# A change to a kernel

A Trainium2 kernel in Tile. Each change is traced through the code before it is run; then its result is given, and at the end why.

## The inputs

From the reference program:

~~~python
D_MODEL = 2048
BATCH = 1
SEQ = 512
DEPTH = 1
D_MIX = D_MODEL
POOL_WIDTH = D_MIX // 2
SSM_WIDTH = D_MIX - POOL_WIDTH
POOL_WINDOWS = (2, 4, 8, 16)
N_POOL_GROUPS = len(POOL_WINDOWS)
POOL_GROUP = POOL_WIDTH // N_POOL_GROUPS
SSM_GROUP = 16
N_SSM_GROUPS = SSM_WIDTH // SSM_GROUP
SSM_STATE = 64
PLE_DIM = 256
EPS = 1e-6
DT_MIN = 1e-3
DT_MAX = 1e-1
A_RE_MAX = -1e-4
HEAD_DIM = 128
N_HEADS_TOTAL = D_MODEL // HEAD_DIM
N_HEADS_A = N_HEADS_TOTAL // 2
N_HEADS_B = N_HEADS_TOTAL - N_HEADS_A
DIFF_QK_DIM = HEAD_DIM // 2
WIDTH_A = N_HEADS_A * HEAD_DIM
WIDTH_B = N_HEADS_B * HEAD_DIM
MIX_WIDTH = WIDTH_A + WIDTH_B
IN_PROJ_WIDTH = 3 * WIDTH_A + 3 * WIDTH_B
DILATED_PATTERNS = ((128, 1), (512, 4), (2048, 16))
D_FF = -(-8 * D_MODEL // (3 * 256)) * 256
ROPE_THETA = 10000.0
RMS_EPS = 1e-6
Q_BLOCK = 128
_drawn_inputs = setup_inputs
def setup_inputs(seed=0):
    out = dict(first_inputs(seed))
    for name, value in second_inputs(seed + 1).items():
        if name != "x":
            out[name + "_2"] = value
    return out
def setup_inputs(seed=0):
    import zlib
    import numpy as np
    out = dict(_drawn_inputs(seed))
    spreads = {}
    factors = {'norm_gain': 5.49,
     'pool_scale': 8.0,
     'a_re': 64.0,
     'a_im': 41.984,
     'log_dt': 42.064,
     'b_re': 59.024,
     'b_im': 59.128,
     'c_re': 59.432,
     'c_im': 58.4,
     'final_gain': 2.741,
     'g_pre_attn_2': 3.83,
     'g_out_a_2': 22.126,
     'lambda_k1_2': 4.821,
     'lambda_q2_2': 64.0,
     'lambda_k2_2': 64.0,
     'g_subln_b_2': 24.564,
     'g_post_attn_2': 10.019,
     'g_pre_ffn_2': 2.985,
     'g_post_ffn_2': 11.849,
     'w_ple_gate': 2.99}
    for name, (base, spread) in spreads.items():
        noise = np.random.default_rng([zlib.crc32(name.encode()), seed]).standard_normal(out[name].shape)
        drawn = base * np.exp(spread * noise) if base else spread * noise
        out[name] = __import__('jax').numpy.asarray(drawn.astype(out[name].dtype))
    for name, factor in factors.items():
        out[name] = (out[name] * factor).astype(out[name].dtype)
    return out
~~~

## The kernel

This version passes the check below. Parts that the changes do not touch are left out, as marked.

~~~python
import math
from contextlib import ExitStack
import numpy as np
import concourse.bass as bass
import concourse.tile as tile
from concourse import mybir
from concourse.masks import make_identity
F32 = mybir.dt.float32
F32R = mybir.dt.float32r
I32 = mybir.dt.int32
AF = mybir.ActivationFunctionType
ALU = mybir.AluOpType
MUL, ADD, SUB, MAX = ALU.mult, ALU.add, ALU.subtract, ALU.max
P = 128
S = 512
D = 2048
KT = D // P
DFF = 5632
# ... lines 19 to 21 left out
C2 = float(np.float32(np.round((2 * math.pi - C1) * 2.0**21) / 2.0**21))
C3 = float(np.float32(2 * math.pi - C1 - C2))
# ... lines 24 to 28 left out
class Kernel:
    def __init__(self, ctx, tc, a, out):
        self.tc, self.nc, self.a, self.out = tc, tc.nc, a, out
        pool = lambda name, **kw: ctx.enter_context(tc.tile_pool(name=name, **kw))
        self.cp = pool("cp", bufs=1)
# ... lines 34 to 51 stand in the diff
        wg = m("w_glu")
        for q in range(4):
            add([(wg, q * 256, 256), (wg, 1024 + q * 256, 256)], 0, 8)
        wp = self.a["w_pool"].rearrange("o g c d -> (o g) c d")
        for q in range(2):
            add([(wp[2 * q], 0, 256), (wp[2 * q + 1], 0, 256)], 0, 2)
        for g in range(4):
            add([(m("w_out"), g * S, S)])
        for g in range(4):
            add([(m("w_ple"), g * S, S)], 0, 2)
            add([(m("w_ple_gate"), g * S, S)])
        for g in (2, 3):
            add([(m("w_ple_gate"), g * S, S)])
        for n, (kind, b) in enumerate(self.BATCHES):
            if n == 3:
                add([(w2, 2048 + b * S, S)])
                for c in (b * S, b * S + 256):
                    add([(w2, c, 256), (w2, 1024 + c, 256)])
                continue
            for c in (0, 1024, 0, 1024, 2048)[2 * (n > 0):]:
                c += 3072 if kind == "b" else 0
                half = [(w2, c + b * 256, 256), (w2, c + 512 + b * 256, 256)]
                add(half if c in (3072, 4096) else [(w2, c + b * S, S)])
        order = [b * 4 + h + (8 if kind == "b" else 0) for kind, b in self.BATCHES for h in range(0, 4, 2)]
        for g in (0, 1, 2, 3, 2, 3):
# ... lines 77 to 94 stand in the diff
        steps = list(steps)
        self.sides.append([steps, max(len(steps) / ticks, least), 0])
        return self.sides[-1]
    def tick(self):
        for s in self.sides:
            s[2] += s[1]
            n = math.ceil(s[2] - 1e-9)
            for f in s[0][:n]:
                if f is not None:
                    f()
            s[0], s[2] = s[0][n:], s[2] - n
        self.sides = [s for s in self.sides if s[0]]
    def finish(self, s):
        for f in s[0]:
            if f is not None:
                f()
        s[0] = []
    @staticmethod
    def steps(g, n):
        def rest():
            for _ in g:
                pass
        return [lambda: next(g, None)] * (n - 1) + [rest]
    def name(self, s):
        self.n += 1
        return f"{s}_{self.n}"
    def pair(self, s):
        return self.t4p.tile([P, 2, S], F32R, tag="t4", name=self.name(s))
    def t4(self, s, shape, dt=F32):
        return self.t4p.tile(shape, dt, tag="t4", name=self.name(s))
    def t2(self, s, shape=(P, S)):
# ... lines 126 to 137 stand in the diff
        self.nc.vector.tensor_tensor(o, x, y, op=op)
    def ts(self, o, x, s1, op0, s2=None, op1=None):
        if op1 is None:
            self.nc.vector.tensor_scalar(o, x, s1, None, op0=op0)
        else:
            self.nc.vector.tensor_scalar(o, x, s1, s2, op0=op0, op1=op1)
    def stt(self, o, x, s, y, op0, op1):
        self.nc.vector.scalar_tensor_tensor(o, x, s, y, op0=op0, op1=op1)
    def act(self, o, x, f, **kw):
        self.nc.scalar.activation(o, x, f, **kw)
    def split(self, pr, src):
# ... lines 149 to 182 stand in the diff
        self.prefetch(self.at + 6, self.at + 3)
        self.at += 1
        return self.wts.pop(self.at - 1)
    def gemm(self, x, tok=False, ps=None, half=None, hook=None):
        nc = self.nc
        nk = len(x)
        ps = ps or [self.mm() for _ in range(4)]
        cs = slice(0, S) if half is None else slice(half * 256, half * 256 + 256)
        def dot(i, k, a, hi, lo):
            c = slice(i * P, i * P + P)
            for j, (wt, xi) in enumerate(((hi, 0), (hi, 1), (lo, 0))):
                fl = dict(start=(k == 0 and j == 0), stop=(k == nk - 1 and j == 2))
                if tok:
                    nc.tensor.matmul(ps[i], x[k][:, xi, c], wt[:, a, :], **fl)
                else:
                    nc.tensor.matmul(ps[i][:, cs], wt[:, a, c], x[k][:, xi, cs], **fl)
        for kp in range(0, nk, self.KP):
            hi, lo = self.piece()
            if nk == self.KP:
                for i in range(4):
                    for a in range(self.KP):
                        dot(i, a, a, hi, lo)
            for a in range(self.KP):
                if hook:
                    hook(kp + a)
                if nk > self.KP:
                    for i in range(4):
                        dot(i, kp + a, a, hi, lo)
                self.tick()
        return ps
# ... lines 213 to 216 left out
        for _ in range(3):
# ... lines 218 to 225 left out
    def rsq(self, ss, n, scale=1.0 / D):
# ... lines 227 to 229 left out
    def rows(self, dst, col, n):
        ps = self.aux("rows")
        for b in range(n):
            self.nc.tensor.transpose(ps[:, b * P:(b + 1) * P], col[:, b:b + 1].to_broadcast([P, P]), self.ident)
        self.nc.vector.tensor_copy(dst, ps[:, :n * P])
# ... lines 235 to 245 left out
        self.act(cs, t, AF.Sin, scale=-1.0, bias=self.halfpi[:shape[0]])
    def exp(self, o, x, shape, tag):
        n, r, p = (self.t2(f"{tag}{q}", shape) for q in "nrp")
        b = self.t2p.tile(list(shape), I32, tag="t2", name=self.name(tag))
# ... lines 250 to 256 left out
        for f in (720, 120, 24, 6, 2, 1):
            self.stt(p, p, 1.0 / f, r, ADD, MUL)
# ... lines 259 to 261 left out
    def setup(self):
        nc, a = self.nc, self.a
        self.ident = self.const("ident", [P, P])
        make_identity(nc, self.ident)
        self.ones = self.const("ones", [P, 1])
        nc.gpsimd.memset(self.ones, 1.0)
        self.halfpi = self.const("halfpi", [P, 1])
        nc.gpsimd.memset(self.halfpi, math.pi / 2)
        vecs = self.const("vecs", [P, sum(n for _, n in VECS)])
        nc.sync.dma_start(vecs, a["vecs"])
        self.act(self.const("warm", [P, 1]), self.halfpi, AF.Identity)
# ... lines 273 to 276 left out
    def load_x(self):
        self.xt = []
        for k in range(0, KT, 2):
            t = self.t4("x", [P, 2, S])
# ... lines 281 to 283 left out
            if k < 8:
                self.prefetch(k // 2 + 1, 0)
        self.X = [None] * KT
    def scale_x(self, k):
        raw, g = self.xt[k], self.cols["norm_gain"][:, k:k + 1]
        pr = self.X[k] = self.pair("X")
# ... lines 290 to 296 stand in the diff
        self.colsum(ps, self.ssx)
        yield
        r1 = self.rsq(ps[:, :4], 4)
        yield
        self.r1row = self.row("r1row")
        self.rows(self.r1row, r1, 4)
    def ssm_scalars(self):
        nc, a, c = self.nc, self.a, self.const
        G = 64
        w = self.t4("ssw", [P, 14, G])
        are, aim, dt, lam, mag, ang, sn, cs, den, nre, t = (w[:, i, :] for i in range(11))
        for h in range(2):
            nc.scalar.dma_start(w[h * 64:h * 64 + 64, 0:2, :], a["aT"].rearrange("i n g -> n i g"))
        nc.scalar.dma_start(dt, a["log_dt"].to_broadcast([P, G]))
        yield
        self.exp(dt, dt, [P, G], "edt")
        yield
        self.ts(lam, are, -1e-4, ALU.min)
        self.tt(mag, lam, dt, MUL)
        self.exp(mag, mag, [P, G], "emg")
        yield
# ... lines 318 to 324 stand in the diff
        self.tt(abr, mag, cs, MUL)
        self.tt(abi, mag, sn, MUL)
        self.tt(den, lam, lam, MUL)
        self.tt(t, aim, aim, MUL)
# ... lines 329 to 331 left out
        q = self.q = c("ssq", [P, 2, G])
# ... lines 333 to 340 left out
        self.tt(qi, qi, t, SUB)
        self.tt(qi, qi, den, MUL)
        tmp = self.t4("sstmp", [P, 2, 4, G])
        yield
        for i, n in ((7, 1), (6, 2), (4, 4)):
            src, dst = slice(8 - n, 8), slice(8 - 2 * n, 8 - n)
            br = pr[:, i:i + 1, :].to_broadcast([P, n, G])
            bi = pi[:, i:i + 1, :].to_broadcast([P, n, G])
            t0, t1 = tmp[:, 0, :n, :], tmp[:, 1, :n, :]
            self.tt(t0, pr[:, src, :], br, MUL)
            self.tt(t1, pi[:, src, :], bi, MUL)
            self.tt(pr[:, dst, :], t0, t1, SUB)
            self.tt(t0, pr[:, src, :], bi, MUL)
            self.tt(t1, pi[:, src, :], br, MUL)
            self.tt(pi[:, dst, :], t0, t1, ADD)
        self.pr, self.pi = pr, pi
# ... lines 357 to 363 left out
    def ssm_tables(self):
        nc, a, q = self.nc, self.a, self.q
        G, N, CH = 64, 64, 16
# ... lines 367 to 410 left out
    def ssm_in_steps(self, h):
        nc = self.nc
        if h == 0:
            self.XS = self.bigp.tile([P, 64, 2, 32], F32, tag="big", name="XS")
# ... lines 415 to 448 left out
        steps = [lambda: pw(0)]
# ... lines 450 to 474 left out
    def ssm_out_steps(self):
# ... lines 476 to 481 left out
        def prep(j, h):
            gs = slice(h * 32 + j * 8, h * 32 + j * 8 + 8)
            T = st["T"][h]
# ... lines 485 to 496 left out
        def mm(j, h, g4):
            hp = slice(h * 64, h * 64 + 64)
            T, o, sx = st["T"][h], st["o", j, h], st["sx", j, h]
            ps = self.aux("mm")
            for gg in range(4):
                g = g4 * 4 + gg
                out = ps[hp, gg * P:(gg + 1) * P]
                nc.tensor.matmul(out, self.U[j][:, h, g, :], T[:, :, g, :], start=True, stop=False)
                nc.tensor.matmul(out, sx[:, g, :], o[:, g].rearrange("p i c -> p (i c)"), start=False, stop=True)
            nc.scalar.copy(st["yv", j][hp, :, g4 * 64:(g4 + 1) * 64].rearrange("p i (g c) -> p g i c", g=4),
                           ps[hp, :].rearrange("p (g i c) -> p g i c", g=4, i=8))
        def fin(j, s2):
            if s2 == 0:
                st["gt", j] = self.t4("g", [P, 2, S])
            gt = [st["gt", j][:, h] for h in range(2)]
            ps = self.aux("fin")
            for b in range(4):
                nc.tensor.transpose(ps[:, b * P:(b + 1) * P], st["yv", j][:, 7 - (4 * s2 + b), :], self.ident)
            for h in range(2):
                self.act(chunked(gt[h])[:, 4 * s2:4 * s2 + 4, :],
                         ps.rearrange("p (b h k) -> p b h k", h=2, k=64)[:, :, h, :], AF.Gelu_apprx_tanh)
# ... lines 518 to 520 left out
        steps = [init, lambda: prep(0, 0)]
# ... lines 522 to 543 left out
    def pool_steps(self):
# ... lines 545 to 553 left out
        def load(f):
            st[f] = self.t2("pu")
            nc.sync.dma_start(st[f], self.pin[f * P:(f + 1) * P, :])
        def mean(f):
            w = 2 << (f // 2)
            u = v = st.pop(f)
            two = self.t4("pv", [P, 2, S])
# ... lines 561 to 568 left out
            pr = self.PX[f] = self.pair("pl")
            nc.scalar.copy(chunked(pr[:, 0, :]), natural(v))
            self.tt(chunked(pr[:, 1, :]), natural(v), chunked(pr[:, 0, :].bitcast(F32)), SUB)
        steps = [init, lambda: load(0)]
# ... lines 573 to 577 left out
    def w_pool(self):
        nc = self.nc
        for gp in range(2):
            hi, lo = self.piece()
# ... lines 582 to 595 left out
    def glu(self):
        nc = self.nc
        self.Y = [None] * 16
        for q in range(4):
# ... lines 600 to 603 left out
            for i in range(2):
# ... lines 605 to 610 left out
                self.split(self.Y[8 + f], sg)
    def w_out(self, ada):
        nc = self.nc
        self.H, self.PX = [], []
        def px(k):
            t = self.t2("p")
            nc.sync.dma_start(t, self.a["pT"][k * P:(k + 1) * P, :])
            self.PX.append(self.pair("px"))
            self.split(self.PX[k], t)
        for g in range(4):
            xs = []
            def load(f):
                xs.append(self.t2("hx"))
                nc.sync.dma_start(xs[-1], self.a["xT"][f * P:(f + 1) * P, :])
            load(4 * g)
            load(4 * g + 1)
            if g == 3:
                self.finish(ada)
                self.side([lambda k=k: px(k) for k in range(2)], 8, 0)
            ps = self.gemm(self.Y)
            for i in range(4):
                if i < 2:
                    load(4 * g + i + 2)
                o = self.t2("ho")
                self.tt(natural(o), chunked(ps[i]), chunked(xs[i]), ADD)
                pr = self.pair("H")
                self.split(pr, o)
                self.H.append(pr)
    def ple(self):
        nc, a = self.nc, self.a
        px = self.PX
# ... lines 642 to 649 stand in the diff
                self.act(sgs[i][:, cs], ps[i][:, cs], AF.Sigmoid)
            for i in range(4):
                f = g * 4 + i
                o, sg = self.h2[f][:, cs], sgs[i]
                self.tt(sg[:, cs], pp[i][:, cs], sg[:, cs], MUL)
                self.tt(o, o, sg[:, cs], ADD)
                sq = acc[0] if f == 0 else self.t2("sq")
                self.act(sq[:, cs], o, AF.Square)
                if f == 0:
                    self.ts(acc[1][:, cs], sq[:, cs], fg2[:, f:f + 1], MUL)
                else:
                    self.tt(acc[0][:, cs], acc[0][:, cs], sq[:, cs], ADD)
                    self.stt(acc[1][:, cs], sq[:, cs], fg2[:, f:f + 1], acc[1][:, cs], MUL, ADD)
        def norm(hf):
            cs = slice(hf * 256, hf * 256 + 256)
            ps = self.aux("norm")
            for j in range(2):
                self.colsum(ps[:, 2 * j:2 * j + 2], acc[j], cs)
# ... lines 668 to 677 left out
            self.rows(self.rrow[:, cs], rr, 2)
            yield
            self.rows(self.rxrow[:, cs], y[:, 0:2], 2)
        self.norm1 = norm
        pps = []
        for g in range(4):
# ... lines 684 to 686 left out
            for i in range(4):
# ... lines 688 to 691 left out
                H = self.H[4 * g + i].bitcast(F32)
# ... lines 693 to 707 left out
    def sumsq(self, acc, src, first, cs=slice(0, S), scale=1.0):
# ... lines 709 to 714 left out
    def colsum(self, ps, acc, cs=slice(0, S)):
# ... lines 716 to 725 left out
    def ada_steps(self):
# ... lines 727 to 729 left out
        def load(i):
            if i < 192 and i not in st:
                c, kp = divmod(i, 8)
                st[i] = self.t4("wa", [P, 2, S])
                nc.sync.dma_start(st[i], w[kp * 256:(kp + 1) * 256, c * S:(c + 1) * S].rearrange("(a p) n -> p a n", p=P))
        def step(c, kp):
# ... lines 736 to 739 left out
            acc, t = st["acc", c], st.pop(c * 8 + kp)
# ... lines 741 to 746 left out
        def turn(c):
            t = self.t2("adt")
            nc.vector.transpose(t, st.pop(("acc", c)))
            st["sum", c] = self.small("ada", 16, 2)
            nc.vector.tensor_reduce(st["sum", c], t.rearrange("p (b i) -> p b i", i=32), axis=mybir.AxisListType.X, op=ADD)
        def fin(c):
            ps = self.aux("fin")
            nc.tensor.matmul(ps[:32, :16], self.quads, st.pop(("sum", c)), start=True, stop=True)
            m = self.mod[:, 4 * c:4 * c + 4]
            for b in range(4):
                nc.vector.tensor_copy(m[b * 32:b * 32 + 32, :], ps[:32, :16].rearrange("p (r b) -> p b r", b=4)[:, b])
            self.tt(m, m, self.cols["b_ada_2"][:, 4 * c:4 * c + 4], ADD)
        def part(c0, c1):
            steps = []
# ... lines 761 to 769 left out
    def mod_begin(self, dst, x, rrow, gain, i):
        co = self.const("como", [P, 16])
# ... lines 772 to 775 left out
    def mod_step(self, k, hf):
        dst, x, rrow, co, sh = self.modding
        cs = slice(hf * 256, hf * 256 + 256)
        t, pr = self.t2("md", [P, 256]), dst[k]
# ... lines 780 to 782 left out
    def attn_tables(self):
        nc, a = self.nc, self.a
        big = self.bigp.tile([P, 8, S], F32, tag="big", name="tab")
# ... lines 786 to 789 left out
        pos = self.t2p.tile([P, S], I32, tag="t2", name="pos")
        nc.gpsimd.dma_start(pos, a["positions_2"].to_broadcast([P, S]))
        nc.vector.tensor_copy(posf, pos)
        for i, (cs, sn) in enumerate(((cosA, sinA), (cosB, sinB))):
# ... lines 794 to 800 left out
        yi = self.t2p.tile([P, S], I32, tag="t2", name="yi")
# ... lines 802 to 834 left out
        ps = self.gemm(x)
# ... lines 836 to 852 left out
        ps = self.gemm(x, tok=True)
# ... lines 854 to 857 left out
    def probs(self, q, k, i, msk, scale, den=None):
        nc = self.nc
        n = (i + 1) * P
        ps = self.aux("probs")
# ... lines 862 to 867 left out
        self.act(p, p, AF.Exp, scale=scale, bias=m, **kw)
        return p
    def small(self, s, n=1, bufs=8):
        return self.cp.tile([P, n], F32, tag="sm" + s, bufs=bufs, name=self.name(s))
    def head_steps(self, kind, qs, ks, v, h, gain, f):
# ... lines 873 to 892 left out
        def turn(i):
            p = st.pop(("p", i))
            pt = self.aux("turn")
            for b in range(i + 1):
                nc.tensor.transpose(pt[:, b * P:(b + 1) * P], p[:, b * P:(b + 1) * P], self.ident)
            st["pT", i] = self.t2("pT", [P, (i + 1) * P])
            nc.scalar.copy(st["pT", i], pt[:, :(i + 1) * P])
        def mix(i):
# ... lines 901 to 905 left out
            junk = self.t2("oq", [P, P])
# ... lines 907 to 909 left out
            den, ss, os = st["den"], st["ss"], st["os"]
# ... lines 911 to 931 left out
    def attn_steps(self, kind, b, heads, q, k, v):
# ... lines 933 to 941 left out
        steps = []
# ... lines 943 to 947 left out
    def attention(self):
# ... lines 949 to 951 left out
        self.order = [b * 4 + h + (8 if kind == "b" else 0) for kind, b in self.BATCHES for h in range(4)]
        self.M = [None] * KT
# ... lines 954 to 959 left out
        def load(f):
            t = self.t2("ml")
            nc.sync.dma_start(t, self.mixd[f * P:(f + 1) * P, :])
            self.M[f] = self.pair("M")
            self.split(self.M[f], t)
        s = self.side(self.norm_steps(self.norm1(1), 1), 32)
        q, k = self.qk(), self.qk()
        for hf in range(2):
            cs = slice(hf * 256, hf * 256 + 256)
            for o in (q, k):
                ps = self.gemm(x, half=hf)
                for i in range(4):
                    nc.scalar.copy(o[i][:, cs], ps[i][:, cs])
            if hf == 0:
                self.finish(s)
        self.side([lambda f=f: x1(f) for f in range(KT)], 40)
        self.adas = self.side(self.ada(12, 20), 165, 0)
        s = None
        for n, (kind, b) in enumerate(self.BATCHES):
            t = (cosB, sinB, 32) if kind == "b" else (cosA, sinA, 64)
            if n == 3:
                break
            if n == 0:
                self.side(self.rope(q, *t) + self.rope(k, *t), 10)
            else:
                q, r = self.project(x, *t)
                self.side(r, 10)
                k, r = self.project(x, *t)
                self.side(r, 10)
            v = self.values(x)
            if s:
                self.finish(s)
            s = self.side(self.attn_steps(kind, b, range(4), q, k, v), (47, 47, 31)[n])
        v = self.values(x)
        qk, r = self.project(x, *t)
        self.finish(s)
        self.keep = True
        self.side([None] * 2 + [lambda f=f: load(f) for f in self.order[:12]], 14)
        s = self.side(r + self.attn_steps(kind, b, (0, 1), qk[:2], qk[2:], v), 16)
        qk, r = self.project(x, *t)
        self.finish(s)
# ... lines 1001 to 1010 stand in the diff
            for i in range(4):
                o = mo[4 * g + i]
                (nc.vector.tensor_copy if i % 2 else nc.scalar.copy)(o[:, cs], ps[i][:, cs])
                self.sumsq(acc[0], o, 4 * g + i == 0, cs)
        def row(dst, acc, cs):
            ps = self.aux("row")
            self.colsum(ps, acc, cs)
            yield
            r = self.rsq(ps[:, :2], 2)
            yield
            self.rows(dst[:, cs], r, 2)
        xr = {}
        def load(f, cs):
            if f < KT:
                xr[f] = self.t2("xr", [P, 2, 256])
                nc.sync.dma_start(xr[f], self.x1d[f * P:(f + 2) * P, cs].rearrange("(f p) n -> p f n", p=P))
        def add(f, cs):
            o = mo[f][:, cs]
            self.stt(o, o, co[:, f:f + 1], prow[:, cs], MUL, MUL)
            self.tt(o, o, xr[f // 2 * 2][:, f % 2], ADD)
            self.sumsq(acc[1], mo[f], f == 0, cs)
        def chain(hf):
            cs = slice(hf * 256, hf * 256 + 256)
            g1, g2 = row(prow, acc[0], cs), row(frow, acc[1], cs)
            n1, n2 = lambda: next(g1, None), lambda: next(g2, None)
            st = [lambda: load(0, cs), None, n1, None, None, lambda: (n1(), n1())]
            st += [lambda f=f: (load(f + 2, cs), add(f, cs), add(f + 1, cs)) for f in range(0, KT, 2)]
            st += [None] * 4 + [n2] + [None] * 2 + [lambda: (n2(), n2())]
            return st + [lambda k=k: self.mod_step(k, hf) for k in range(KT)]
        for g in range(4):
            for i in range(2):
                t = self.t4("mo", [P, 2, S])
                mo += [t[:, 0, :], t[:, 1, :]]
            if g < 2:
                evict(g, self.gemm(M), slice(0, S))
            else:
                evict(g, self.gemm(M, half=0), slice(0, 256))
        self.finish(self.adas)
        self.tt(co, self.mod[:, 32:48], self.cols["g_post_attn_2"], MUL)
        F = self.M
        self.mod_begin(F, mo, frow, ("g_pre_ffn_2",), 3)
        s = self.side(chain(0), 32)
        for g in (2, 3):
# ... lines 1054 to 1066 stand in the diff
            for i in range(4):
                nc.tensor.transpose(ps[:, i * P:(i + 1) * P], mo[4 * q + i][:, b * P:(b + 1) * P], self.ident)
# ... lines 1069 to 1142 stand in the diff
    "w_down_2",
]
VECS = [
    ("norm_gain", 16), ("pool_scale", 8), ("final_gain", 16), ("g_pre_attn_2", 16), ("g_post_attn_2", 16),
    ("g_pre_ffn_2", 16), ("g_post_ffn_2", 16), ("c_2", 16), ("b_ada_2", 96), ("g_out_a_2", 1), ("g_subln_b_2", 1),
]
def layouts(a):
    r = {n: a[n] for n in INS}
    r["xT"] = a["x"][0].reshape(64, 8, D).transpose(2, 1, 0).reshape(D, S)
    r["pT"] = a["p"][0, 0].T
    r["vecs"] = np.concatenate([a[n].reshape(-1, P) for n, _ in VECS]).T
    r["aT"] = np.stack([a["a_re"][0].T, a["a_im"][0].T])
# ... lines 1155 to 1162 left out
def body(ctx, tc, a, out, dbg=None):
    K = Kernel(ctx, tc, a, out)
    K.dbg = dbg
    with tc.manual_schedule(engines=ORDERED):
        blocks(K, a, dbg)
ORDERED = {mybir.EngineType.PE}
class Lazy:
    def __init__(self, tiles, order):
        self.tiles, self.order = tiles, order
    def __len__(self):
        return len(self.order)
    def __getitem__(self, k):
        return self.tiles[self.order[k]]
def blocks(K, a, dbg):
    K.setup()
    K.load_x()
    with K.tc.manual_schedule(engines={mybir.EngineType.Activation, mybir.EngineType.DVE}):
# ... lines 1180 to 1184 left out
    K.ud = [K.dram(f"ud{f}", [8, 16 * 512]) for f in range(8)]
# ... lines 1186 to 1191 left out
    ps = K.gemm(K.X, hook=lambda k: K.scale_x(k + 4) if k + 4 < KT else None)
    first = [K.t2("u") for _ in range(4)]
    for i in range(4):
        K.nc.scalar.copy(first[i], ps[i])
    with K.tc.high_priority():
        next(norm, None)
    K.finish(s)
    out, halve = K.ssm_out_steps()
    K.side([lambda: next(norm, None)] + [lambda i=i: put(i, first[i], first[i]) for i in range(4)], 5)
    ssm = K.side([None] + K.steps(K.ssm_tables(), 5) + [None] * 4 + K.ssm_in_steps(0) + K.ssm_in_steps(1)
                 + out[:1] + K.ssm_scan_steps() + out[1:], 111)
    ps = K.gemm(K.X)
    for i in range(4):
        put(4 + i, K.t2("u"), ps[i])
    K.pin, K.pgate, K.sgate = (K.dram(n, [1024, S]) for n in ("pin", "pgate", "sgate"))
    K.ada_setup()
    K.ada = K.ada_steps()
    ada = K.side(K.ada(0, 5), 96, 0)
# ... lines 1210 to 1212 left out
    K.finish(ssm)
    K.finish(ada)
    for f in halve:
        f()
    K.side(K.pool_steps(), 30)
    K.glu()
    K.w_pool()
    K.side([None] * 24 + [x for f in K.steps(K.attn_tables(), 7) for x in (f, None, None, None, None)], 90)
    ada = K.side(K.ada(5, 9), 48, 0)
    K.w_out(ada)
    ada = K.side(K.ada(9, 12), 60, 0)
# ... lines 1224 to 1230 stand in the diff
    nc = bacc.Bacc("TRN2", target_bir_lowering=False, num_devices=1)
    arrays, aps = {}, {}
    for n, v in layouts({n: np.asarray(v) for n, v in inputs.items()}).items():
        arrays[f"in_{n}_dram"] = v
        aps[n] = nc.dram_tensor(f"in_{n}_dram", v.shape, mybir.dt.from_np(v.dtype), kind="ExternalInput").ap()
    out = nc.dram_tensor("out_0_dram", (1, S, D), F32, kind="ExternalOutput").ap()
    with tile.TileContext(nc) as tc, ExitStack() as ctx:
        body(ctx, tc, aps, out)
    return run_bass_kernel_spmd(nc, [arrays], core_ids=[0]).results[0]["out_0_dram"]
~~~

## The check

Each version is built for the chip and then run in the instruction-level simulator with its race detector on. The run must end, and the outputs must be finite and agree with the reference within bounds. A version can fail by a data race, a semaphore race, a deadlock, NaN or inf, wrong values, a read of memory that it has not written, or a refusal by the build. The simulator fills memory that was never written with NaN and refuses most reads of bytes that still belong to an earlier tile. Tile gives a tile its slot at its first write; tiles of one tag take their slots in the order in which the code first writes them, while other ready work may be reordered; a deadlock over slots is found when the kernel is built. The race detector takes semaphore waits and drains, with what follows from them, as order. Queue order serves between TensorE's matmuls and transposes, except in the row-tile case below; on another engine it does not order a compute instruction's write after an earlier compute instruction's read, whatever the distance. It also counts as data races, when nothing orders them, two engines on one PSUM bank and 32-partition quadrant, reads included; two matmuls from different row tiles of one tiling mode into one bank and quadrant; and two Pool instructions in which different Q7 cores both read or both write the same 16 partitions, the cores being counted from each operand's start partition. A wait on an engine's compute instruction covers its earlier compute instructions. Most reads of SBUF or PSUM bytes last written under another tensor's name are refused, padding included.

## Change 1, to the kernel above

~~~diff
--- before.py
+++ after.py
@@ -34,18 +34,21 @@
         self.wp = pool("wp", bufs=1)
         self.t4p = pool("t4p", bufs=30)
         self.t2p = pool("t2p", bufs=8)
-        self.bigp = pool("bigp", bufs=1)
+        self.low = ExitStack()
+        self.rowp = self.low.enter_context(tc.tile_pool(name="rowp", bufs=1))
+        self.bigp = self.low.enter_context(tc.tile_pool(name="bigp", bufs=1))
         self.mmp = pool("mmp", bufs=5, space=bass.MemoryType.PSUM)
         self.auxp = pool("auxp", bufs=3, space=bass.MemoryType.PSUM)
         self.dp = pool("dp", bufs=1, space=bass.MemoryType.DRAM)
         self.n = 0
         self.sides = []
+        self.ctx = ctx
         self.make_plan()
     def make_plan(self):
         m = lambda n: self.a[n].rearrange("o k n -> (o k) n")
         win, w2 = m("w_in"), m("w_in_2")
         groups = []
-        add = lambda segs, k0=0, nk=KT: groups.append((segs, k0, nk))
+        add = lambda segs, k0=0, nk=KT: groups.append((segs, range(k0, k0 + nk, self.KP)))
         for c0 in (2048, 0, 1024, 3072):
             for g in range(2):
                 add([(win, c0 + g * S, S)])
@@ -77,18 +80,18 @@
             for k in order:
                 add([(m("w_out_2"), g * S, S)], k, 2)
         g2, u2, d2 = m("w_gate_2"), m("w_up_2"), m("w_down_2")
-        for kind, n in self.FFN:
-            if kind == "u":
-                add([(g2, n * 256, 256), (u2, n * 256, 256)])
-            else:
-                for q in range(4):
-                    add([(d2, q * S, S)], 4 * n, 4)
-        self.pieces = [(segs, k0 + k) for segs, k0, nk in groups for k in range(0, nk, self.KP)]
+        for n in (0, 1, 0, 1, *range(2, self.NS)):
+            add([(g2, n * 256, 256), (u2, n * 256, 256)])
+        for n in range(self.NS, self.NU):
+            groups.append((((g2, n * 256), (u2, n * 256)), range(-8, 0)))
+        for q in range(4):
+            groups.append(([(d2, q * S, S)], self.down_order(q)))
+        self.pieces = [(segs, k) for segs, ks in groups for k in ks]
         self.at = self.loaded = self.halved = 0
         self.raw, self.wts = {}, {}
-    FFN = [("u", 0), ("u", 1)] * 2
-    for _n in range(11):
-        FFN += [("u", 2 * _n + 2), ("d", _n), ("u", 2 * _n + 3)] if _n < 10 else [("d", _n)]
+    NU, NS, STAY = DFF // 256, 22, 6
+    def down_order(self, q):
+        return range(0, DFF // P, 2) if q % 2 == 0 else range(DFF // P - 2, -1, -2)
     KP = 2
     BATCHES = (("b", 0), ("b", 1), ("a", 0), ("a", 1))
     def side(self, steps, ticks, least=1):
@@ -126,12 +129,14 @@
         return self.t2p.tile(list(shape), F32, tag="t2", name=self.name(s))
     def const(self, s, shape, dt=F32):
         return self.cp.tile(list(shape), dt, tag=s, name=self.name(s))
+    def wide(self, s, shape=(P, S)):
+        return self.rowp.tile(list(shape), F32, tag=s, name=self.name(s))
     def mm(self):
         return self.mmp.tile([P, S], F32, tag="mm", name=self.name("mm"))
     def aux(self, s):
         return self.auxp.tile([P, S], F32, tag="aux", name=self.name(s))
     def row(self, s):
-        return self.cp.tile([P, S], F32, tag="row", name=self.name(s))
+        return self.rowp.tile([P, S], F32, tag="row", name=self.name(s))
     def dram(self, s, shape):
         return self.dp.tile(list(shape), F32, tag=s, name=s)
     def tt(self, o, x, y, op):
@@ -149,34 +154,68 @@
         self.nc.scalar.copy(pr[:, 0, :], src)
         self.tt(pr[:, 1, :], src, pr[:, 0, :].bitcast(F32), SUB)
     def prefetch(self, nload, nsplit):
+        while self.loaded < min(nload, len(self.pieces)):
+            self.load()
+        while self.halved < min(nsplit, len(self.pieces)):
+            for f in self.halve_steps():
+                f()
+    def load(self):
         nc, KP = self.nc, self.KP
-        while self.loaded < min(nload, len(self.pieces)):
-            segs, k0 = self.pieces[self.loaded]
-            raw = self.wp.tile([P, KP, S], F32, tag="raw", bufs=4, name=self.name("raw"))
-            o = 0
+        segs, k0 = self.pieces[self.loaded]
+        raw = self.wp.tile([P, KP, S], F32, tag="raw", bufs=4, name=self.name("raw"))
+        o = 0
+        if k0 < 0:
+            v = raw.rearrange("p w (b c) -> p w b c", b=4)
+            for i, (w, c0) in enumerate(segs):
+                rows = lambda k: slice(k * P, k * P + P)
+                nc.sync.dma_start(v[:, i, 0:2], w[rows(k0 + 8), c0:c0 + 256].rearrange("p (b c) -> p b c", b=2))
+                nc.sync.dma_start(v[:, i, 3], w[rows(k0 + 16), c0:c0 + P])
+                nc.sync.dma_start(v[:, i, 2], w[rows(k0 + 16), c0 + P:c0 + 256])
+        else:
             for w, c0, n in segs:
                 for k in self.parts(self.loaded):
                     nc.sync.dma_start(raw[:, k, o:o + n], w[(k0 + k.start) * P:(k0 + k.stop) * P, c0:c0 + n]
                                       .rearrange("(a p) n -> p a n", p=P))
                 o += n
-            self.raw[self.loaded] = raw
-            self.loaded += 1
-        while self.halved < min(nsplit, len(self.pieces)):
-            raw = self.raw.pop(self.halved)
-            if self.halved < len(self.pieces) - 8:
-                hi = self.wp.tile([P, KP, S], F32R, tag="whi", bufs=3, name=self.name("whi"))
-                lo = self.wp.tile([P, KP, S], F32R, tag="wlo", bufs=3, name=self.name("wlo"))
-            else:
-                hi, lo = self.pair("whi"), self.pair("wlo")
-            for k in self.parts(self.halved):
+        self.raw[self.loaded] = raw
+        self.loaded += 1
+    def halve_steps(self):
+        nc, KP, n = self.nc, self.KP, self.halved
+        raw, k0 = self.raw.pop(n), self.pieces[n][1]
+        self.halved += 1
+        if n < len(self.pieces) - 4:
+            hi = self.wp.tile([P, KP, S], F32R, tag="whi", bufs=3, name=self.name("whi"))
+            lo = self.wp.tile([P, KP, S], F32R, tag="wlo", bufs=3, name=self.name("wlo"))
+        else:
+            hi, lo = self.pair("whi"), self.pair("wlo")
+        if k0 < 0:
+            return self.halve_sums(n, raw, hi, lo)
+        def plain():
+            for k in self.parts(n):
                 h, l, r = hi[:, k], lo[:, k], raw[:, k]
-                if self.halved < 2 * KT // KP:
+                if n < 2 * KT // KP:
                     h, l = (t.rearrange("p a (f c g) -> p (a f) c g", f=4, c=16) for t in (h, l))
                     r = r.rearrange("p a (f g c) -> p (a f) c g", f=4, c=16)
                 nc.scalar.copy(h, r)
                 self.tt(l, r, h.bitcast(F32), SUB)
-            self.wts[self.halved] = (hi, lo)
-            self.halved += 1
+        self.wts[n] = (hi, lo)
+        return [plain]
+    def halve_sums(self, n, raw, hi, lo):
+        nc = self.nc
+        t = self.sp.tile([P, 2, 3, P], F32, tag="T", bufs=2, name=self.name("T"))
+        th, tl = (self.sp.tile([P, 2, 3, P], F32R, tag=g, bufs=3, name=self.name(g)) for g in ("thi", "tlo"))
+        v, hv, lv = (x.rearrange("p w (b c) -> p w b c", b=4) for x in (raw, hi, lo))
+        b = lambda i: v[:, :, i]
+        def one():
+            self.tt(t[:, :, 0], b(0), b(1), ADD)
+            self.tt(b(1), b(1), b(2), ADD)
+            nc.scalar.copy(hv, v)
+        def two():
+            self.tt(t[:, :, 1], t[:, :, 0], b(2), ADD)
+            self.tt(t[:, :, 2], t[:, :, 1], b(3), ADD)
+            nc.scalar.copy(th, t)
+        self.wts[n] = (hv, lv, th, tl)
+        return [one, two, lambda: self.tt(lv, v, hv.bitcast(F32), SUB), lambda: self.tt(tl, t, th.bitcast(F32), SUB)]
     def parts(self, n):
         return [slice(k, k + 1) for k in range(self.KP)] if n == 0 else [slice(0, self.KP)]
     def piece(self):
@@ -290,7 +329,7 @@
         self.act(pr[:, 0, :], raw, AF.Identity, scale=g)
         self.stt(pr[:, 1, :], raw, g, pr[:, 0, :].bitcast(F32), MUL, SUB)
         if k == 0:
-            self.ssx = self.const("rxrow", [P, S])
+            self.ssx = self.wide("rxrow")
         self.sumsq(self.ssx, raw, k == 0)
     def norm_x(self):
         ps = self.aux("norm_x")
@@ -318,7 +357,7 @@
         self.tt(ang, aim, dt, MUL)
         self.trig(sn, cs, ang, [P, G], "sst")
         yield
-        pr, pi = c("acc1", [P, 9, G]), c("acc2", [P, 9, G])
+        pr, pi = self.wide("acc1", [P, 9, G]), self.wide("acc2", [P, 9, G])
         abr, abi = pr[:, 7, :], pi[:, 7, :]
         nc.vector.memset(pr[:, 8, :], 1.0)
         nc.vector.memset(pi[:, 8, :], 0.0)
@@ -642,8 +681,8 @@
         self.h2 = []
         fg2 = self.const("fg2", [P, 16])
         self.tt(fg2, self.cols["final_gain"], self.cols["final_gain"], MUL)
-        acc = [self.const("acc1", [P, S]), self.const("acc2", [P, S])]
-        self.rrow, self.rxrow = self.row("rrow"), self.const("rxrow", [P, S])
+        acc = [self.wide("acc1"), self.wide("acc2")]
+        self.rrow, self.rxrow = self.row("rrow"), self.wide("rxrow")
         def evict(g, ps, pp, cs):
             sgs = [self.t2("sg") for _ in range(4)]
             for i in range(4):
@@ -1001,10 +1040,10 @@
         self.side(r + self.attn_steps(kind, b, (2, 3), [0, 0] + qk[:2], [0, 0] + qk[2:], v), 11)
         self.modding = self.H = None
     def w_out2(self):
-        nc, a = self.nc, self.a
+        nc, a, tc = self.nc, self.a, self.tc
         mo = []
-        acc = [self.const("acc1", [P, S]), self.const("acc2", [P, S])]
-        prow, frow = self.row("rrow"), self.const("rxrow", [P, S])
+        acc = [self.wide("acc1"), self.wide("acc2")]
+        prow, frow = self.row("rrow"), self.wide("rxrow")
         co = self.const("cogt", [P, 16])
         M = Lazy(self.M, self.order)
         def evict(g, ps, cs):
@@ -1054,13 +1093,11 @@
             evict(g, self.gemm(M, half=1), slice(256, S))
         self.finish(s)
         s = self.side(chain(1), 32)
-        us = {}
+        self.us = [self.dram(f"us{n}", [256, S]) for n in range(self.NU)]
         for n in range(2):
-            us[n] = self.up(self.gemm(F, half=0), slice(0, 256))
+            self.up(n, self.gemm(F, half=0), slice(0, 256))
         self.finish(s)
-        for n in range(2):
-            self.up(self.gemm(F, half=1), slice(256, S), us[n])
-        self.F, self.M = F, None
+        self.low.close()
         self.x2d = self.dram("x2d", [S, D])
         def turn(b, q):
             ps = self.aux("turn")
@@ -1069,74 +1106,206 @@
             t = self.t2("xo")
             nc.scalar.copy(t, ps)
             nc.sync.dma_start(self.x2d[b * P:(b + 1) * P, q * S:(q + 1) * S], t)
-        self.side([lambda b=b, q=q: turn(b, q) for q in range(4) for b in range(4)], 16)
-        return us
-    def up(self, ps, cs=slice(0, S), us=None):
-        us = us or [self.pair("u") for _ in range(2)]
+        s = self.side([lambda b=b, q=q: turn(b, q) for q in range(4) for b in range(4)], 16)
+        self.F, self.M = F, None
+        if self.NS < self.NU:
+            self.sp = self.ctx.enter_context(tc.tile_pool(name="sp", bufs=1, reuse_waits="tile"))
+            self.C = [None] * 8
+            self.side([None] * 8 + [x for k in range(4) for x in (lambda k=k: self.sums(k), *[None] * 5)], 32)
+        for n in range(2):
+            self.up(n, self.gemm(F, half=1), slice(256, S))
+        self.finish(s)
+        for n in range(2, self.NS):
+            hook = None
+            if n == self.NS - 1 < self.NU - 1:
+                hook = lambda k: self.sums(k // 2 + 1) if k in (6, 8, 10, 12) else None
+            self.up(n, self.gemm(F, hook=hook))
+    def up(self, n, ps, cs=slice(0, S)):
         for i in range(2):
             t = self.t2("u")
             self.act(t[:, cs], ps[i][:, cs], AF.Silu)
             self.tt(t[:, cs], t[:, cs], ps[2 + i][:, cs], MUL)
-            self.nc.scalar.copy(us[i][:, 0, cs], t[:, cs])
-            self.tt(us[i][:, 1, cs], t[:, cs], us[i][:, 0, cs].bitcast(F32), SUB)
-        return us
-    def ffn(self, us):
-        nc = self.nc
-        f, r, x2 = [], [None] * 4, {}
+            self.nc.gpsimd.dma_start(self.us[n][i * P:(i + 1) * P, cs], t[:, cs])
+    def sums(self, k):
+        nc = self.nc
+        A, B = self.F[k], self.F[k + 8]
+        x, y = self.t2("sa"), self.t2("sb")
+        for t, pr in ((x, A), (y, B)):
+            v = pr.bitcast(F32)
+            self.tt(t, v[:, 0, :], v[:, 1, :], ADD)
+        s, r = self.t2("s12", (P, 2, 256)), self.t2("s34", (P, 2, 256))
+        self.tt(s[:, 0], y[:, 256:], x[:, 256:], SUB)
+        self.tt(s[:, 1], s[:, 0], x[:, :256], ADD)
+        self.tt(r[:, 0], x[:, :256], x[:, 256:], SUB)
+        self.tt(r[:, 1], s[:, 1], y[:, :256], SUB)
+        s12 = self.t4("s12", [P, 2, 2, 256], F32R)
+        if k % 2 == 0:
+            self.s3 = self.t4("s3", [P, 2, 2, 256], F32R)
+            if k < 4:
+                self.s4 = self.t4("s4", [P, 2, 2, 256], F32R)
+        s3 = self.s3[:, k % 2]
+        s4 = self.s4[:, k % 2] if k < 4 else A[:, :, 256:]
+        for pr, src in ((s12, s), (s3, r[:, 0]), (s4, r[:, 1])):
+            nc.scalar.copy(pr[:, 0], src)
+            self.tt(pr[:, 1], src, pr[:, 0].bitcast(F32), SUB)
+        op = lambda t: (t[:, 0], t[:, 1])
+        self.C[k] = (op(A[:, :, :256]), op(s12[:, :, 1]), op(B[:, :, :256]), op(s3), op(s12[:, :, 0]), op(s4),
+                     op(B[:, :, 256:]))
+    RIGHT = ((0, 0), (1, 1), (0, 3), (0, 1), (1, 0), (0, 2), (1, 2))
+    def seven(self, n, todo, after):
+        nc = self.nc
+        ps = [(self.mm if j < 5 else lambda: self.aux("p7"))().rearrange("p (w t) -> p w t", w=2) for j in range(7)]
+        c, v, w = (self.t2(x, (P, 2, 256)) for x in ("c1", "cv", "cw"))
+        out = [self.t2(f"c{x}", (P, 2, 256)) for x in (11, 22, 12, 21)]
+        ev = {
+            0: lambda: nc.scalar.copy(c, ps[0]),
+            1: lambda: self.tt(v, ps[1], c, SUB),
+            2: lambda: self.tt(out[0], ps[2], c, ADD),
+            3: lambda: self.tt(w, v, ps[3], SUB),
+            4: lambda: (self.tt(out[1], w, ps[4], SUB), self.tt(v, v, ps[4], SUB)),
+            5: lambda: self.tt(out[2], v, ps[5], SUB),
+            6: lambda: self.tt(out[3], ps[6], w, SUB),
+        }
+        def fin(j, tile, half):
+            o = out[j]
+            self.act(o[:, 0], o[:, 0], AF.Silu)
+            self.tt(o[:, 0], o[:, 0], o[:, 1], MUL)
+            nc.gpsimd.dma_start(self.us[n][tile * P:(tile + 1) * P, half * 256:half * 256 + 256], o[:, 0])
+        rest = [ev[4], ev[5], ev[6], lambda: fin(0, 0, 0), lambda: fin(1, 1, 1), lambda: fin(2, 1, 0),
+                lambda: fin(3, 0, 1)]
+        for k in range(8):
+            W = self.take()
+            steps = self.ahead() + [lambda: None] * 4
+            plan = {0: steps[0], 1: steps[1], 3: steps[2], 5: steps[3]}
+            for j, (part, slot) in enumerate(self.RIGHT):
+                hi, lo = W[2 * part:2 * part + 2]
+                for s in range(2):
+                    for i, (wt, xi) in enumerate(((hi, 0), (hi, 1), (lo, 0))):
+                        nc.tensor.matmul(ps[j][:, s], wt[:, s, slot], self.C[k][j][xi],
+                                         start=(k == 0 and s == 0 and i == 0), stop=(k == 7 and s == 1 and i == 2))
+                if k == 7 and j == 0:
+                    ev[0]()
+                if j in plan:
+                    plan[j]()
+                if k == 7 and 1 <= j <= 3:
+                    ev[j]()
+                if todo and (k > 0 or j > 0):
+                    todo.pop(0)()
+            for f in after.get(k, ()):
+                f()
+            self.tick()
+        return rest
+    def take(self):
+        while self.halved <= self.at:
+            self.prefetch(0, self.halved + 1)
+        self.at += 1
+        return self.wts.pop(self.at - 1)
+    def ahead(self):
+        self.prefetch(self.at + 5, 0)
+        return self.halve_steps() if self.halved < self.at + 2 else []
+    def ffn(self):
+        nc = self.nc
+        f, x2, us = [None] * 8, {}, {}
         fv = lambda b, q: f[b * 2 + q // 2][:, q % 2, :]
         out = self.out.rearrange("o s d -> (o s) d")
-        def down(n, us):
-            if n == 0:
-                f.extend(self.t4("f", [P, 2, S]) for _ in range(8))
-            for q in range(4):
-                ps = self.gemm(us, tok=True)
-                for b in range(4):
-                    if n == 0:
-                        nc.vector.tensor_copy(fv(b, q), ps[b])
-                    else:
-                        self.tt(fv(b, q), fv(b, q), ps[b], ADD)
+        order = [(q, k // 2) for q in range(4) for k in self.down_order(q)]
+        raws, ready = {}, [0, 0]
+        NU, R = self.NU, self.STAY
+        def fetch(nload, nsplit):
+            while ready[0] < min(nload, len(order)):
+                i = ready[0]
+                if i < NU or i % NU >= R:
+                    u = order[i][1]
+                    raws[i] = [self.t2("ur") for _ in range(2)]
+                    for j in range(2):
+                        nc.sync.dma_start(raws[i][j], self.us[u][j * P:(j + 1) * P, :])
+                ready[0] += 1
+            while ready[1] < min(nsplit, len(order)):
+                i = ready[1]
+                if i in raws:
+                    us[i] = [self.pair("u") for _ in range(2)]
+                    for pr, src in zip(us[i], raws.pop(i)):
+                        self.split(pr, src)
+                else:
+                    us[i] = us[i // NU * NU - 1 - i % NU]
+                ready[1] += 1
+        if self.NS < NU:
+            with self.tc.manual_schedule(engines={mybir.EngineType.Activation, mybir.EngineType.DVE}):
+                todo = []
+                for n in range(self.NS, NU):
+                    after = {}
+                    if n == NU - 1:
+                        after = {k: [lambda k=k: fetch(k - 4, k - 5)] for k in (5, 6, 7)}
+                    todo = self.seven(n, todo, after)
+                for g in todo:
+                    g()
+        self.F = self.C = None
         def gain():
             co = self.const("cogf", [P, 16])
             self.tt(co, self.mod[:, 80:96], self.cols["g_post_ffn_2"], MUL)
-            self.G = self.bigp.tile([P, 4, S], F32, tag="big", name="G")
+            self.G = [self.t4("G", [P, 2, S]) for _ in range(2)]
             for q in range(4):
-                self.rows(self.G[:, q, :], co[:, 4 * q:4 * q + 4], 4)
+                self.rows(self.G[q // 2][:, q % 2], co[:, 4 * q:4 * q + 4], 4)
                 yield
-        def x2_load(b, q):
-            x2[b, q] = self.t2("x2")
-            nc.sync.dma_start(x2[b, q], self.x2d[b * P:(b + 1) * P, q * S:(q + 1) * S])
-        ada = self.side([None] * 20 + self.ada(20, 24), 200)
-        for kind, n in self.FFN[4:-1]:
-            if kind == "u":
-                us[n] = self.up(self.gemm(self.F))
-            else:
-                down(n, us.pop(2 * n) + us.pop(2 * n + 1))
-            if n == 12 and kind == "u":
+        ss = self.const("ssf", [P, 4, 4])
+        def square(b, q):
+            junk = self.t4("fq", [P, S])
+            self.act(junk, fv(b, q), AF.Square, accum_out=ss[:, b, q:q + 1])
+        def scale(b, q):
+            self.tt(fv(b, q), fv(b, q), self.G[q // 2][:, q % 2], MUL)
+        def x2_load(b):
+            x2[b] = [self.t4("x2", [P, 2, S]) for _ in range(2)]
+            for h in range(2):
+                nc.sync.dma_start(x2[b][h].rearrange("p a n -> p (a n)"), self.x2d[b * P:(b + 1) * P, h * 1024:h * 1024 + 1024])
+        ada = self.side([None] * 4 + self.ada(20, 24), 80)
+        i = 0
+        for q in range(4):
+            if q % 2 == 0:
+                for b in range(4):
+                    f[b * 2 + q // 2] = self.t4("f", [P, 2, S])
+            ps = [self.mm() for _ in range(4)]
+            tail = 4 if q == 3 else 0
+            if q == 3:
+                self.side([lambda b=b: x2_load(b) for b in range(4)], 20, 0)
+            for n in range(NU - tail):
+                fetch(i + 4, i + 2)
+                hi, lo = self.piece()
+                u, k0 = us.pop(i) if i % NU < NU - R or q == 3 else us[i], order[i][1]
+                for a in range(2):
+                    for b in range(4):
+                        for j, (xi, wt) in enumerate(((0, hi), (1, hi), (0, lo))):
+                            nc.tensor.matmul(ps[b], u[a][:, xi, b * P:(b + 1) * P], wt[:, a, :],
+                                             start=(n == a == j == 0), stop=(n == NU - 1 and a == 1 and j == 2))
+                    self.tick()
+                i += 1
+            if q == 3:
+                break
+            for b in range(4):
+                nc.vector.tensor_copy(fv(b, q), ps[b])
+            self.side([None] * 2 + [lambda b=b, q=q: square(b, q) for b in range(4)], 12)
+            if q == 1:
                 self.finish(ada)
-                self.side(self.steps(gain(), 5), 10)
-        self.F = None
-        us = us.pop(20) + us.pop(21)
-        w = [[self.piece() for _ in range(2)] for _ in range(4)]
-        ss = self.const("ssf", [P, 4, 4])
+                self.side(self.steps(gain(), 5) + [lambda b=b, q=q: scale(b, q) for q in range(2) for b in range(4)], 30)
+            if q == 2:
+                self.side([None] * 4 + [lambda b=b: scale(b, 2) for b in range(4)], 20)
+        fetch(i + 4, i + 4)
+        w = [self.piece() for _ in range(4)]
+        u = [us.pop(i + n) for n in range(4)]
         for b in range(4):
-            for q in range(4):
-                x2_load(b, q)
-                ps = self.mm()
-                for k in range(4):
-                    hi, lo = w[q][k // 2]
-                    for j, (xi, wt) in enumerate(((0, hi), (1, hi), (0, lo))):
-                        nc.tensor.matmul(ps, us[k][:, xi, b * P:(b + 1) * P], wt[:, k % 2, :],
-                                         start=(k == 0 and j == 0), stop=(k == 3 and j == 2))
-                self.tt(fv(b, q), fv(b, q), ps, ADD)
-                junk = self.t4("fq", [P, S])
-                self.act(junk, fv(b, q), AF.Square, accum_out=ss[:, b, q:q + 1])
-                self.tt(fv(b, q), fv(b, q), self.G[:, q, :], MUL)
+            for n in range(4):
+                for a in range(2):
+                    for j, (xi, h) in enumerate(((0, 0), (1, 0), (0, 1))):
+                        nc.tensor.matmul(ps[b], u[n][a][:, xi, b * P:(b + 1) * P], w[n][h][:, a, :],
+                                         start=False, stop=(n == 3 and a == 1 and j == 2))
+            junk = self.t4("fq", [P, S])
+            self.act(junk, ps[b], AF.Square, accum_out=ss[:, b, 3:4])
+            self.tt(fv(b, 3), ps[b], self.G[1][:, 1], MUL)
             s1 = self.small("s", 1)
             nc.vector.tensor_reduce(s1, ss[:, b], axis=mybir.AxisListType.X, op=ADD)
             r = self.rsq(s1, 1)
-            for q in range(4):
-                self.stt(x2[b, q], fv(b, q), r, x2[b, q], MUL, ADD)
-                nc.sync.dma_start(out[b * P:(b + 1) * P, q * S:(q + 1) * S], x2[b, q])
+            for h in range(2):
+                self.stt(x2[b][h], f[2 * b + h], r, x2[b][h], MUL, ADD)
+                nc.sync.dma_start(out[b * P:(b + 1) * P, h * 1024:h * 1024 + 1024], x2[b][h].rearrange("p a n -> p (a n)"))
 INS = [
     "w_in", "w_pool", "log_dt", "d_skip", "w_glu", "w_out", "w_ple", "w_ple_gate", "positions_2", "w_ada_2",
     "w_in_2", "lambda_q1_2", "lambda_k1_2", "lambda_q2_2", "lambda_k2_2", "w_out_2", "w_gate_2", "w_up_2",
@@ -1224,7 +1393,8 @@
     K.ple()
     K.finish(ada)
     K.attention()
-    K.ffn(K.w_out2())
+    K.w_out2()
+    K.ffn()
 def kernel(**inputs):
     import concourse.bacc as bacc
     from concourse.bass_utils import run_bass_kernel_spmd
~~~

### Trace

1. The hunks, in order.
 - Pools: `rowp` and `bigp` move onto a separate ExitStack `self.low`. `t4p` stays at `bufs=30`, `t2p` at 8.
 - Plan: groups carry a range of k. All gate/up groups now come first, then four down groups of 22 pieces each. `NU, NS, STAY = DFF // 256, 22, 6`.
 - `wide`, `row`: tags `rxrow`, `acc1`, `acc2`, `row` move from `cp` to `rowp`.
 - `prefetch` is split into `load` and `halve_steps`. The last 4 pieces take hi/lo from tag `t4` (formerly the last 8). `halve_sums` is new.
 - `scale_x`, `ssm_scalars`, `ple`, `w_out2`: the renamed allocations.
 - `w_out2`: DRAM `us{n}`, `self.low.close()`, and the ups written to DRAM.
 - `sums`, `seven`, `take`, `ahead`: new.
 - `ffn`: rewritten, with `f`, `G`, `x2`, `fq` and the u pairs all in tag `t4`.
 - `blocks`: the call is split in two.

2. Which branches run? DFF // 256 = 5632 / 256 = 22, so NU = 22 and NS = 22. `if self.NS < self.NU` is false both times. `n == self.NS - 1 < self.NU - 1` at n = 21 is 21 < 21, also false. `range(self.NS, self.NU)` is empty, so no piece has k0 < 0. The pool `sp`, `sums`, `seven`, `halve_sums`, `take` and `ahead` never run.

3. Piece plan. Gate/up is n = 0, 1, 0, 1, 2..21, or 24 groups of 8 pieces. `w_out2` consumes half 0 of 0 and 1, half 1 of 0 and 1, then 2..21: the same order. The down groups give k = 0, 2..42 for even q and 42, 40..0 for odd q. In `ffn`, `order` takes k // 2 from the same `down_order`, so weight rows 256u.. meet `us[u]`. First trip: i = 0, u = 0, k0 = 0. Middle: i = 22, u = 21, k0 = 42. Last: i = 87, u = 0, k0 = 0. All agree.

4. Does `halve_steps` change a plain piece? `self.halved` is incremented early, but `n` is kept and used in `parts(n)` and in the layout test, and `wts[n]` is set before `piece` pops it. With `raw` bufs=4, loads reach at+5 and splits at+2, so three raws are pending. This closes.

5. Is anything in `low` used after `close`? `prow`, `frow` and `acc` are used by `chain(1)`, and `self.finish(s)` empties that side directly before `self.low.close()`. `G` no longer sits in `bigp`. In the SBUF stack `bigp` and `rowp` are the last two opened; `mmp` and `auxp` are PSUM and `dp` is DRAM. The moved tags keep their sizes, so the SBUF total does not grow. No printed line reads a closed tile.

6. Ups through DRAM. For n = 0, half 0 writes columns 0..255 of `us0` rows 0..127 and 128..255, and half 1 writes 256..511. Both come from `t[:, cs]`, bytes that Silu and the product have just written. The read `nc.sync.dma_start(raws[i][j], self.us[u][...])` covers [128, 512], all of it written. The DMA runs F32 to F32 on the gpsimd queue, with no PSUM operand. The tensor is a `dp` pool tile, so its write and read are tracked accesses. Closed.

7. Reuse of u. At i = 22, `us[22 // 22 * 22 - 1 - 0]` = us[21], u = 21. At i = 27 it is us[16], u = 16. At i = 44 it is us[43], u = 0. Entries with i % 22 >= 16 are not popped for q < 3, so they exist. At i = 21 twelve u tiles are live. With 4 f tiles, the G tiles and some `wa` tiles, that stays under 30.

8. PSUM. Each q takes four `mm` tiles out of 5 and evicts them before the next q's later banks are needed. The final quarter keeps accumulating with `start=False` into the ps tiles that the 18 earlier trips opened (`start=(n == a == j == 0)`), one group per bank. `stop` falls on n == 3 in the tail. ScalarE's Square and VectorE's product read one bank, and Tile orders any two engines on a bank within one tile, here `ps[b]`. Closed.

9. Slots of `t4` at the end of `ffn`. Which tiles must be alive together?
 - f: `self.t4("f", [P, 2, S])`, four at q = 0 and four at q = 2, making 8. Every one is read by the closing `self.stt(x2[b][h], f[2 * b + h], r, x2[b][h], MUL, ADD)`.
 - x2: `x2[b] = [self.t4("x2", [P, 2, S]) for _ in range(2)]` for four b makes 8. The side has 4 steps at 0.2 per tick, and q = 3 gives 18 × 2 = 36 ticks, so all eight are loaded before the tail. Each lives until its output DMA.
 - G: G[1] is read by the final `self.tt(fv(b, 3), ps[b], self.G[1][:, 1], MUL)`, making 1. G[0] is finished after the q = 1 scales.
 - u: `fetch(i + 4, i + 4)` at i = 84 covers 84..87. 84 % 22 = 18, which is at least 6, so these are new pairs, two per i, making 8.
 - w: `w = [self.piece() for _ in range(4)]`. These are exactly the pieces failing `n < len(self.pieces) - 4`, so `hi, lo = self.pair("whi"), self.pair("wlo")` makes 8.
 Sum: 8 + 8 + 1 + 8 + 8 = 33, and `fq` adds one. The pool has 30.

10. Can some be returned before the others are written? The tail loop is b outside, n inside, in manual PE order. At b = 0, n = 3 the matmul reads u[3] and w[3], while u[0] and w[0] are still owed to b = 3, n = 0. So all 16 operand tiles are live at b = 0, n = 3. No f or x2 tile can leave earlier: f[0], f[1] and x2[0] leave only after ps[0] has its last matmul, which is that same trip. Operands, f and x2 alone come to 32, above 30, with G and junk left out.

11. Could the order of first writes avoid it? In code order the 8 x2 loads precede the last u and w pairs, and tiles of one tag are first written in that order. The last splits of u or w therefore wait for a slot. The slots wait for output b = 0, which waits for ps[0], which waits for those splits. The cycle is closed on every schedule. The old tail fitted: 8 f + 16 w + 4 u = 28 plus one `fq` = 29, with x2 in `t2` and G in `bigp`.

12. Weighing. No race, unwritten read or wrong index appeared in steps 2 to 8. The hidden lines hold no release that could help, since the tail is fully printed. The slot shortage of steps 9 to 11 is certain, and the scheduler should meet it at build time, before any simulated instruction. The forecast is a deadlock over `t4` slots.

Verdict before the run: it deadlocks (chance of passing: 6 in 100).

### Result

The version deadlocked.

~~~text
DeadlockException: Deadlock detected!
Tile wlo_4374_26477 (needed by I-26479, InstTensorTensor from kernel.py::143) is waiting for a slot of tag 't4' of pool 't4p' (bufs=30); all of that tag's slots are held by G_4104_24899, f_3744_22968, f_3745_22969, f_3746_22970, f_3747_22971, f_4091_24870, f_4092_24871, f_4093_24872, f_4094_24873, u_4361_26420, u_4362_26421, u_4367_26458, u_4368_26459, u_4369_26464, u_4370_26465, u_4371_26470, u_4372_26471, whi_4357_26388, whi_4363_26426, whi_4373_26476, wlo_4358_26389, wlo_4364_26427, x2_4247_25768, x2_4248_25769, x2_4259_25854, x2_4260_25855, x2_4278_25956, x2_4279_25957, x2_4294_26052, x2_4 [cut]
If the tiles on a line above must be live at the same time, raise bufs= for their tag or give some of them another tag.
  line 1407, in kernel: with tile.TileContext(nc) as tc, ExitStack() as ctx:
~~~

## Trying a fix

Steps 9 to 11 found it. The list holds 8 f, 8 x2, G_4104, 8 u and 5 weight tiles, 30 together, while wlo_4374 waits. Six operands must leave tag t4; whi and wlo, three slots each, idle in the tail and can take them.

~~~diff
--- before.py
+++ after.py
@@ -184,5 +184,5 @@
         raw, k0 = self.raw.pop(n), self.pieces[n][1]
         self.halved += 1
-        if n < len(self.pieces) - 4:
+        if n < len(self.pieces) - 1:
             hi = self.wp.tile([P, KP, S], F32R, tag="whi", bufs=3, name=self.name("whi"))
             lo = self.wp.tile([P, KP, S], F32R, tag="wlo", bufs=3, name=self.name("wlo"))
~~~

Three of the four tail pieces now fill the three whi and three wlo slots, whose earlier pieces end in the trips before. Tag t4 then holds 8 f, 8 x2, 1 G, 8 u and 2 weight tiles, 27, leaving three slots for fq. No space is added. The split of the third piece waits only for the last piece before the tail, so no cycle remains. The risk is a fault in the new ffn or its DRAM traffic that the failed build hid. Chance of passing: 85 in 100.

The patched version passed the check.

The run confirms that the count of 27 fits 30 slots and that no fault was hidden behind it; the patched version was not run on a chip. The patch cures the fault. "Six operands must leave tag t4" overstates: the 33 tiles are all still owed a read when the first `fq` is written, so 34 against 30 asks for four, and the patch moves six. Three tail pieces give up their own `t4` tiles and share the `whi` and `wlo` slots with earlier pieces. The change is otherwise kept.

## Why change 1 failed

The rule comes from the message and the stated check: tiles of one tag that must be live together have to fit its slots. Before the change, `x2` stood in `t2` and `G` in `bigp`, so the old tail's tiles of `t4` stayed at 29. With the loop over n inside the loop over b, `ps[0]` alone already needs every operand of the tail.

On a chip. The build stops while the instructions are being ordered, so no program exists and nothing reaches a chip.

The trace in hindsight. The forecast was right. Step 9 decided it, step 10 showed why no operand leaves early, and step 11 closed the cycle. Recounted, the 33 holds, as do the 32 of step 10 and the old tail's 28 plus one `fq`. Step 7's "stays under 30" named `wa` tiles without a full sum, so it was a guess, and it counted `G` tiles at i = 21, where none exists yet, since `gain` runs only after q = 1; the reported stop is in the tail. Step 11 left open whether a `u` or a `w` split waits first: the message names a `wlo`. The patched version passed with the upper projection, the DRAM path and the reuse of `u` untouched, which supports the closings of steps 3 to 8.

To carry over. When a change moves more buffers onto one pool tag, find the point where the most tiles of that tag are still owed an access, add the tiles that must be written there before any of those can be released, and compare the sum with `bufs`.
